# A change to a kernel

A Trainium2 kernel in raw Bass. Each change is traced through the code before it is run; then its result is given, and at the end why.

## The inputs

From the reference program:

~~~python
D_MODEL = 2048
BATCH = 1
SEQ = 256
DEPTH = 1
ML_HEADS = 8
ML_QK_DIM = D_MODEL // 2 // ML_HEADS
ML_V_DIM = D_MODEL // ML_HEADS
ML_QK_WIDTH = ML_HEADS * ML_QK_DIM
ML_WIDTH = ML_HEADS * ML_V_DIM
GATE_SOFTCAP = 15.0
DN_HEADS = 16
DN_HEAD_DIM = D_MODEL // DN_HEADS
DN_WIDTH = DN_HEADS * DN_HEAD_DIM
CONV_WIDTH = 4
CHUNK = 64
NORM_EPS = 1e-6
IN_SIZES = (ML_QK_WIDTH, ML_QK_WIDTH, ML_WIDTH, ML_WIDTH, ML_WIDTH, ML_HEADS, ML_HEADS,
            3 * DN_WIDTH, DN_WIDTH, DN_HEADS, DN_HEADS,
            D_MODEL, D_MODEL)
IN_DIM = sum(IN_SIZES)
OUT_DIM = ML_WIDTH + DN_WIDTH
GRID_W = 64
CTX_LEN = 256
MIX_WIDTH = D_MODEL
DA_HEADS = 8
DA_QK_DIM = 64
DA_V_DIM = 2 * DA_QK_DIM
DA_WIDTH = DA_HEADS * DA_V_DIM
NA_HEADS = 8
NA_HEAD_DIM = 128
NA_WIDTH = NA_HEADS * NA_HEAD_DIM
NA_WIN_ROWS = 8
NA_WIN_COLS = 16
Q_BLOCK = 128
ROPE_BASE = 10000.0
SUBLN_EPS = 1e-5
IN_COLS = 4 * DA_WIDTH + 4 * NA_WIDTH
NA_OFF = 4 * DA_WIDTH
_drawn_inputs = setup_inputs
def setup_inputs(seed=0):
    out = dict(first_inputs(seed))
    for name, value in second_inputs(seed + 1).items():
        if name != "x":
            out[name + "_2"] = value
    return out
def setup_inputs(seed=0):
    import zlib
    import numpy as np
    out = dict(_drawn_inputs(seed))
    spreads = {}
    factors = {'ml_i_bias': 8.0,
     'ml_norm_w': 8.0,
     'dn_norm_w': 4.661,
     'norm_g_2': 8.0,
     'b_mod_2': 4.325,
     'lam_q1_2': 64.0,
     'lam_k1_2': 64.0,
     'lam_q2_2': 6.157,
     'lam_k2_2': 5.509,
     'subln_g_2': 36.472,
     'rpb_2': 8.0,
     'final_g_2': 8.449}
    for name, (base, spread) in spreads.items():
        noise = np.random.default_rng([zlib.crc32(name.encode()), seed]).standard_normal(out[name].shape)
        drawn = base * np.exp(spread * noise) if base else spread * noise
        out[name] = __import__('jax').numpy.asarray(drawn.astype(out[name].dtype))
    for name, factor in factors.items():
        out[name] = (out[name] * factor).astype(out[name].dtype)
    return out
~~~

## The kernel

This version passes the check below. Parts that the changes do not touch are left out, as marked.

~~~python
from collections import namedtuple
from contextlib import ExitStack
import concourse.bass as bass
from concourse import mybir
F32 = mybir.dt.float32
F32R = mybir.dt.float32r
ALU = mybir.AluOpType
ACT = mybir.ActivationFunctionType
AX = mybir.AxisListType.X
T = 256
D = 2048
KT = D // 128
NEG = -1.0e30
KB = 1024
NW, MLW, NG, CV, CC, BM, DNW, SUB, CONV, VCOLS = 0, 16, 32, 48, 64, 80, 128, 129, 130, 322
# ... lines 16 to 27 left out
    for half in range(2):
# ... lines 29 to 32 left out
    for half in range(2):
# ... lines 34 to 59 left out
def end(kind, n):
    return LAST[NUMBER[kind, n]]
class Steps:
    def __init__(self, sem, steps):
        self.sem, self.place, self.count = sem, {s: i for i, s in enumerate(steps)}, 0
        assert len(self.place) == len(steps)
    def at(self, step, k=0):
        return self.sem, k * len(self.place) + self.place[step] + 1
    def inc(self, step, k=0):
        self.count += 1
        assert self.at(step, k)[1] == self.count, (step, k, self.count)
        return self.sem, 1
def timetable():
    plan = {s: [] for s in range(-1, NS)}
    def steps(stage, first, count, rate=1.0):
        for k in range(count):
# ... lines 76 to 87 stand in the diff
            steps("mod", 128 + 18 * g + 2 * i, 1)
        steps("mod", 128 + 18 * g + 17, 1)
    for half in range(2):
        steps(("ml", half), end("mlv", 2 * half + 1) + 1, 7)
# ... lines 92 to 113 left out
def hybrid_program(nc, A, out):
    with ExitStack() as ctx:
        def sb(name, shape, dt=F32):
            return ctx.enter_context(nc.sbuf_tensor(name, shape, dt))
# ... lines 118 to 131 left out
        def pad(n, k):
            return (n, [128, k * 256], F32)
        ident = sb("ident", [128, 128])
        ones = sb("ones", [128, 128])
        mask0 = sb("mask0", [128, 256])
        lmask = sb("lmask", [128, 7, 128])
        perm = sb("perm", [128, 128])
        cosT = sb("cosT", [128, 256])
# ... lines 140 to 148 stand in the diff
        colBe = sb("colBe", [128, 2, 16])
        colNB = sb("colNB", [128, 2, 16])
# ... lines 151 to 169 left out
        U = overlay(32 * KB,
# ... lines 171 to 175 left out
        R = overlay(80 * KB,
                    [("qk", [128, 8, T], F32), ("vv", [128, 4, T], F32),
                     ("yth", [128, 2, 4, T], F32),
                     ("E", [128, 4, 384], F32), ("PT", [128, 4, 384], F32), ("NT", [128, 4, 384], F32),
                     ("NM", [128, 2, 4, 128], F32), ("X", [128, 2, 4, 128], F32),
# ... lines 181 to 189 stand in the diff
                     ("yacc", [128, 2, D], F32)],
                    [("qT", [128, 8, T], F32), ("kT", [128, 8, T], F32), ("vml", [128, 2, D], F32),
                     ("hA", [128, 2, D], F32),
# ... lines 193 to 203 left out
        Z = overlay(16 * KB,
# ... lines 205 to 209 left out
                    [("fg", [128, D], F32), ("gmat", [128, 2, 128], F32)])
        uH, uL, hH, hL = U["uH"], U["uL"], R["hH"], R["hL"]
        oaH, oaL, obH, obL = (U[n] for n in ("oaH", "oaL", "obH", "obL"))
# ... lines 213 to 219 stand in the diff
        OA, qT2, kTaC, vaC, kTbC, vbC = (R[n] for n in ("OA", "qT2", "kTaC", "vaC", "kTbC", "vbC"))
        OB2, SGb, xhat = R["OB2"], R["SGb"], R["xhat"]
        hfin, res, growb = R["hfin"], R["res"], R["growb"]
        wmr, macc, cin, fw = (Z["wm0"], Z["wm1"]), Z["macc"], Z["cin"], Z["fw"]
        E1, E2, att, aT, bias = (Z[n] for n in ("E1", "E2", "att", "aT", "bias"))
        fg, gmat = Z["fg"], Z["gmat"]
        W1, U1, R2 = (E[:, :, 128 * i:128 * i + 128] for i in range(3))
        zth = yth[:, 0, :, :].rearrange("p (a b) t -> p a (b t)", a=2)
        ztmp = yth[:, 1, :, :].rearrange("p (a b) t -> p a (b t)", a=2)
# ... lines 229 to 234 stand in the diff
        out_rows = out.rearrange("b (t p) d -> p (b t) d", p=128)
        rpb = A["rpb_by_offset"]
        mul, add, sub, mx, mn = ALU.mult, ALU.add, ALU.subtract, ALU.max, ALU.min
        def f32(ap):
            return ap.bitcast(F32)
# ... lines 240 to 243 left out
        def half(bank, j):
            return bank[:, 256 * j:256 * j + 256]
        def sem(name):
            return ctx.enter_context(nc.semaphore(name))
        def steps(name, *names):
            return Steps(sem(name), names)
        x_in = [sem(f"x_in{n}") for n in range(4)]
        ident_in, vcol_in, rb_in, wsm_in = (sem(n + "_in") for n in ("ident", "vcol", "rb", "wsm"))
# ... lines 252 to 260 left out
        nx_act = steps("nx_act", "warm", "s0", "s1", "s2", "s3", "sqrt", "x1")
# ... lines 262 to 266 left out
        TU, THB, THA, TCTX, THX, TOA, TOB = 0, 8, 16, 24, 32, 40, 44
        def claim(e, bank, b, freed, *known):
            if bank[b] is not None and bank[b] not in known:
                e.wait_ge(*bank[b])
            bank[b] = freed
# ... lines 272 to 284 left out
        def turn_act(e, base, H, pairs, scale, shift, *free):
            for k in range(pairs):
# ... lines 287 to 290 left out
                for j in range(2):
                    c = 2 * k + j
                    a = e.activation(H[:, c, :], half(SB[k % 4], j), ACT.Identity, scale=scale(c),
                                     bias=shift(c) if shift else 0.0)
                a.then_inc(*tr_act.inc("h", base + k))
                yield
        def turn_dve(e, base, H, L, pairs, scale, shift):
            for k in range(pairs):
# ... lines 299 to 311 left out
                else:
                    for j, name in enumerate(("k", "l")):
                        c = 2 * k + j
# ... lines 315 to 435 stand in the diff
            e.tensor_scalar(colBe[:, :, :], colBe[:, :, :], 1.0, None, add).then_inc(*g_dve.inc("b1"))
            e.wait_ge(*g_dve.at("b1"))
# ... lines 438 to 490 stand in the diff
            e.reciprocal(o, o).then_inc(*says.inc("inv"))
            e.wait_ge(*says.at("inv"))
# ... lines 493 to 521 left out
            e.tensor_scalar(xin[:, 0, :], xin[:, 0, :], st[:, 4:5], None, mul).then_inc(*nx_dve.inc("x0"))
        cond_act = steps("cond_act", "e")
        cond_dve = steps("cond_dve", "a", "r", "s")
        def condition_act(e):
            e.activation(csil[:, :], vcol[:, CV:CV + 32], ACT.Exp, scale=-1.0).then_inc(*cond_act.inc("e"))
            yield
        def condition_dve(e):
# ... lines 529 to 532 left out
            e.reciprocal(csil[:, :], csil[:, :]).then_inc(*cond_dve.inc("r"))
            e.wait_ge(*cond_dve.at("r"))
            e.tensor_tensor(csil[:, :], csil[:, :], vcol[:, CV:CV + 32], mul).then_inc(*cond_dve.inc("s"))
            yield
# ... lines 537 to 556 stand in the diff
            n, kind = divmod(r, 3)
            banks = GB[2 * (r % 2):2 * (r % 2) + 2]
            y, th = yth[:, 0], yth[:, 1]
            e.wait_ge(*slot.at("mm", end("qkv", r)))
            if r == 0:
                e.wait_ge(*init.at("taps"))
            else:
                e.wait_ge(*cv_dve.at("dst", r - 1))
            for j in range(4):
                a = e.activation(y[:, j, :], half(banks[j // 2], j % 2), ACT.Identity,
                                 scale=col(CONV + 144 + 16 * kind + 4 * n + j), bias=0.0)
# ... lines 568 to 573 left out
            if kind < 2:
# ... lines 575 to 582 left out
                for b in range(2):
                    e.activation(sq[:, 2 * b:2 * b + 2, :], SB[2 + b][:, :], ACT.Ln,
                                 bias=eps[:, 0:1]).then_inc(*l2_act.inc(f"ln{b}", m))
# ... lines 586 to 649 left out
        def chain_turns():
# ... lines 651 to 671 stand in the diff
                if h == 0:
                    e.wait_ge(*l2_pool.at("n", 2 * n + 1))
                claim(e, bank, a, qd_dve.at(f"p{h}", n))
                claim(e, bank, a + 1, qd_dve.at(f"p{h}", n), qd_dve.at(f"p{h - 2}", n) if h >= 2 else None)
                e.matmul(SB[a][:, :], qk[:, 4 + h, 0:128], qk[:, h::4, :], start=True, stop=True, skip_group_check=True)
                e.matmul(SB[a + 1][:, 0:256], qk[:, 4 + h, 128:256], qk[:, h::4, 128:256], start=True, stop=True,
                         skip_group_check=True).then_inc(*qd_pe.inc(f"k{h}", n))
# ... lines 679 to 717 left out
            for h in range(4):
                m = e.matmul(SB[0][:, 128 * h:128 * h + 128], XT[:, 0, h, :], vt[:, 0, h, :], start=True, stop=True,
                             skip_group_check=True)
# ... lines 721 to 724 left out
            for h in range(4):
                m = e.matmul(SB[1][:, 128 * h:128 * h + 128], NT[:, h, 128:256], W1[:, h, :], start=True, stop=True,
                             skip_group_check=True)
# ... lines 728 to 731 left out
            for h in range(4):
                m = e.matmul(SB[2][:, 128 * h:128 * h + 128], XT[:, 1, h, :], R2[:, h, :], start=True, stop=True,
                             skip_group_check=True)
            m.then_inc(*qd_pe.inc("u", n))
            claim(e, bank, 3, qd_dve.at("o0", n))
            for h in range(4):
                m = e.matmul(SB[3][:, 128 * h:128 * h + 128], PT[:, h, 0:128], U1[:, h, :], start=True, stop=True,
                             skip_group_check=True)
            m.then_inc(*qd_pe.inc("o0", n))
            yield
            e.wait_ge(*qd_dve.at("U2", n))
            claim(e, bank, 0, qd_dve.at("o1", n))
            for h in range(4):
                o = SB[0][:, 128 * h:128 * h + 128]
                e.matmul(o, PT[:, h, 128:256], U1[:, h, :], start=True, stop=False, skip_group_check=True)
                m = e.matmul(o, PT[:, h, 256:384], U2[:, h, :], start=False, stop=True, skip_group_check=True)
# ... lines 748 to 759 stand in the diff
            for i in range(2):
                e.wait_ge(*qd_pe.at(f"x{i}", n))
                e.activation(X[:, i], SB[2 * i][:, :], ACT.Copy).then_inc(*qd_act.inc(f"x{i}", n))
            yield
            for turn in chain_turns():
                for i, s, l in turn:
                    b = 2 ** l
                    if s == "z" and i:
                        e.wait_ge(*qd_pe.at(f"z{l}1", n))
# ... lines 769 to 781 left out
            e.wait_ge(*qd_pe.at("o1", n))
# ... lines 783 to 789 left out
            e.activation(r, r, ACT.Ln, scale=1.0 / 128, bias=eps[:, 0:1]).then_inc(*qd_act.inc("ln", n))
            e.wait_ge(*qd_act.at("ln", n))
# ... lines 792 to 812 stand in the diff
                a, b = (SB[0], SB[1]) if h % 2 == 0 else (SB[2], SB[3])
                e.wait_ge(*qd_pe.at(f"k{h}", n))
                if h == 0:
                    e.wait_ge(*qd_act.at("E", n))
# ... lines 817 to 838 left out
            be = [colBe[:, i, 4 * n:4 * n + 4].unsqueeze(2).to_broadcast([128, 4, 128]) for i in range(2)]
# ... lines 840 to 842 left out
            e.wait_ge(*qd_pe.at("r", n))
            e.tensor_tensor(R2, four(SB[1]), vt[:, 1], add).then_inc(*qd_dve.inc("R", n))
            yield
            e.wait_ge(*qd_pe.at("u", n))
            e.tensor_tensor(U2[:, :, :], four(SB[2]), be[1], mul).then_inc(*qd_dve.inc("U2", n))
# ... lines 848 to 850 left out
            for i, b in ((0, 3), (1, 0)):
                e.tensor_tensor(OB[:, i, 512 * n:512 * n + 512].rearrange("p (h c) -> p h c", h=4), four(SB[b]),
# ... lines 853 to 858 stand in the diff
            e.wait_ge(*qd_dve.at("p3", n))
# ... lines 860 to 902 left out
        gb_act, yb_dve = steps("gb_act", "t0", "t1"), steps("yb_dve", "y0", "y1")
        def gate_b_act(e, n, banks):
            if n:
                e.wait_ge(*yb_dve.at("y1", n - 1))
            else:
                e.wait_ge(*tr_dve.at("l", THB + 7))
            for i in range(2):
                e.activation(thb[:, i, :], banks[i][:, :], ACT.Tanh, scale=0.5).then_inc(*gb_act.inc(f"t{i}", n))
        def out_b_dve(e, n, banks):
            e.wait_ge(*gb_act.at("t1", n))
            for i in range(2):
                e.scalar_tensor_tensor(out=yacc[:, i, 512 * n:512 * n + 512], in0=thb[:, i, :], scalar=1.0,
                                       in1=banks[i][:, :], op0=add, op1=mul).then_inc(*yb_dve.inc(f"y{i}", n))
# ... lines 916 to 922 stand in the diff
            if kind == "mlv":
                return vml[:, j, 512 * m:512 * m + 512]
            return (qT if kind == "mlq" else kT)[:, 4 * m + 2 * j:4 * m + 2 * j + 2, :]
        def ml_copy_act(e, kind, m, banks):
            e.activation(ml_to(kind, m, 0), banks[0][:, :], ACT.Copy).then_inc(*ml_act.inc("c", ML[kind, m]))
        def ml_copy_dve(e, kind, m, banks):
            e.tensor_copy(ml_to(kind, m, 1), banks[1][:, :]).then_inc(*ml_dve.inc("c", ML[kind, m]))
        def ml_pe(e, bank, hf):
            for k in range(5):
# ... lines 932 to 939 stand in the diff
                    v = [vml[:, i, 256 * h:256 * h + 256] for i in range(2)]
                    e.wait_ge(*mq_dve.at("p", h))
                    claim(e, bank, 2, mv_dve.at("d0", h))
                    claim(e, bank, 3, mv_dve.at("d1", h))
                    for o, l, r, a, b in ((SB[2][:, 0:256], p[:, 0:128], v[0], True, True),
# ... lines 945 to 949 left out
                        m = e.matmul(o, l, r, start=a, stop=b, skip_group_check=True)
                    m.then_inc(*mv_pe.inc("o", h))
# ... lines 952 to 963 stand in the diff
                if k:
                    h = 4 * hf + k - 1
# ... lines 966 to 969 left out
                if k < 4:
                    h = 4 * hf + k
                    e.wait_ge(*mq_dve.at("e", h))
                    e.activation(Em[:, h % 2, :], Em[:, h % 2, :], ACT.Exp).then_inc(*mq_act.inc("x", h))
# ... lines 974 to 978 left out
            e.activation(s, s, ACT.Exp, scale=-0.5).then_inc(*mn_act.inc("rs", hf))
            yield
        def mlstm_dve(e, hf):
            for k in range(5):
# ... lines 983 to 987 left out
                        e.tensor_copy(den[:, i, h:h + 1], SB[2 + i][:, 256:257]).then_inc(*mv_dve.inc(f"d{i}", h))
# ... lines 989 to 1004 stand in the diff
            a, b = 4 * hf, 4 * hf + 4
# ... lines 1006 to 1010 left out
            e.scalar_tensor_tensor(out=x, in0=d, scalar=-1.0, in1=d, op0=mul, op1=mx).then_inc(*mn_dve.inc("ab", hf))
            e.wait_ge(*mn_dve.at("ab", hf))
            e.tensor_tensor(x, x, colEn[:, :, a:b], mx).then_inc(*mn_dve.inc("mx", hf))
            e.wait_ge(*mn_dve.at("mx", hf))
# ... lines 1015 to 1305 left out
        KC = {(u.kind, u.n): k for k, u in enumerate(
# ... lines 1307 to 1836 left out
        def _(e):
# ... lines 1838 to 1843 left out
            stages = {"u": turn_dve(e, TU, uH, uL, 8, lambda c: col(NW + c), None), "gates": gates_dve(e),
# ... lines 1845 to 1856 left out
            for s in range(NS):
# ... lines 1858 to 1860 left out
                take_turns(stages, s)
# ... lines 1862 to 1875 stand in the diff
                if s == end("ga", 0):
                    gate_a_pool(e)
                if s == end("sb", 1):
# ... lines 1879 to 1881 left out
        def _(e):
            bank = [None] * 4
            e.wait_ge(ident_in, 16)
            stages = {"u": turn_pe(e, bank, TU, xin, 8, nx_dve.at("x0"), nx_act.at("x1")), "gates": gates_pe(e, bank),
# ... lines 1886 to 1900 left out
def _constants(np):
    f = np.float32
    ident = np.eye(128, dtype=f)
    s, t = np.arange(128)[:, None], np.arange(256)[None, :]
    mask0 = np.where(t < s, f(NEG), f(0)).astype(f)
# ... lines 1906 to 1925 left out
def kernel(**inputs):
# ... lines 1927 to 1934 left out
    arrays["c_vcol"] = np.ascontiguousarray(np.concatenate([
# ... lines 1936 to 1946 stand in the diff
    off = np.arange(64)[None, :] - np.arange(64)[:, None] + 15
    wide = np.pad(a["rpb_2"][0], ((0, 0), (0, 0), (48, 48)))
    arrays["rpb_by_offset"] = np.ascontiguousarray(wide[:, :, off + 48])
# ... lines 1950 to 1959 left out
~~~

## The check

Each version is built for the chip and then run in the instruction-level simulator with its race detector on. The run must end, and the outputs must be finite and agree with the reference within bounds. A version can fail by a data race, a semaphore race, a deadlock, NaN or inf, wrong values, a read of memory that it has not written, or a refusal by the build. The simulator fills memory that was never written with NaN and refuses most reads of bytes that still belong to an earlier tile.

## Change 1, to the kernel above

~~~diff
--- before.py
+++ after.py
@@ -76,12 +76,13 @@
             plan[first + int(k / rate)].append(stage)
     steps("u", -1, 3, 100)
     steps("u", 0, 5)
-    steps("gates", 5, 23, 1.0)
+    steps("gates", 5, 13, 1.0)
     steps("cond", 60, 2)
     for k in range(12):
         steps(("cv", k), end("qkv", k), 9 if k % 3 < 2 else 6)
     for n in range(4):
-        steps(("quad", n), end("qkv", 3 * n + 2) + 6, 27, 1.2)
+        steps(("quad", n), end("qkv", 3 * n + 2) + 6, 1)
+        steps(("quad", n), end("qkv", 3 * n + 2) + 7, 27, 1.2)
     steps("hb", end("dnz", 3) + 2, 8, 1.2)
     for g in range(12):
         for i in range(8):
@@ -140,9 +141,7 @@
         sinT = sb("sinT", [128, 256])
         nmask = sb("nmask", [128, 64])
         vcol = sb("vcol", [128, VCOLS])
-        rb = sb("rb", [16, 4])
-        rowG = sb("rowG", [16, 256])
-        rowM = sb("rowM", [8, 256])
+        rb = sb("rb", [128, 4])
         colA = sb("colA", [128, 2, 8])
         colEn = sb("colEn", [128, 2, 8])
         colG = sb("colG", [128, 2, 16])
@@ -181,9 +180,9 @@
                      ("XT", [128, 2, 4, 128], F32), ("Yp", [128, 2, 4, 128], F32),
                      ("vt", [128, 2, 4, 128], F32), ("U2", [128, 4, 128], F32),
                      ("sq", [128, 4, T], F32), ("OB", [128, 2, D], F32)],
-                    [pad("p8", 20), ("s_junk", [128, D], F32), ("wsm", [128, KT, 48], F32),
-                     ("wsH", [128, KT, 48], F32R), ("wsL", [128, KT, 48], F32R),
-                     ("gsm", [128, 2, 48], F32), ("rw", [16, 14, 256], F32)],
+                    [pad("p8", 20), ("wsm", [128, KT, 48], F32), ("wsH", [128, KT, 128], F32R),
+                     ("wsL", [128, KT, 128], F32R), ("rw", [128, 12, 256], F32)],
+                    [pad("p9", 31), ("s_junk", [128, D], F32)],
                     [pad("p1", 64), ("xin", [128, 2, D], F32)],
                     [("hH", [128, KT, T], F32R), ("hL", [128, KT, T], F32R), pad("p2", 16),
                      ("thb", [128, 2, 512], F32), ("tmp", [128, 2, 512], F32), pad("p3", 8),
@@ -213,7 +212,7 @@
         kTaX, vaX, kTbX, vbX = (U[n] for n in ("kTaX", "vaX", "kTbX", "vbX"))
         qk, vv, yth, E, PT, NT, NM = (R[n] for n in ("qk", "vv", "yth", "E", "PT", "NT", "NM"))
         X, XT, Yp, vt, U2, sq, OB = (R[n] for n in ("X", "XT", "Yp", "vt", "U2", "sq", "OB"))
-        s_junk, wsm, wsH, wsL, gsm, rw, xin = (R[n] for n in ("s_junk", "wsm", "wsH", "wsL", "gsm", "rw", "xin"))
+        s_junk, wsm, wsH, wsL, rw, xin = (R[n] for n in ("s_junk", "wsm", "wsH", "wsL", "rw", "xin"))
         thb, yacc = R["thb"], R["yacc"]
         qT, kT, vml, hA, mth, mtmp, Em, PTm = (R[n] for n in ("qT", "kT", "vml", "hA", "mth", "mtmp", "Em", "PTm"))
         hres, tha = R["hres"], R["tha"]
@@ -229,6 +228,8 @@
         GB = [ctx.enter_context(nc.psum_tensor(f"GB{i}", [128, 512], F32)) for i in range(4)]
         SB = [ctx.enter_context(nc.psum_tensor(f"SB{i}", [128, 512], F32)) for i in range(4)]
         h1d = nc.dram_tensor("h1_spill", [128, 2, D], F32).ap()
+        rowGd = nc.dram_tensor("decay_rows", [16, 256], F32).ap()
+        rowMd = nc.dram_tensor("maximum_rows", [8, 256], F32).ap()
         weights = {n: A[k].rearrange("a (kt p) c -> p (a kt) c", p=128) for n, k in (
             ("w_in", "w_in"), ("w_out", "w_out"), ("w_in2", "w_in_2"), ("w_out2", "w_out_2"), ("w_mod", "w_mod_2"))}
         x_rows = A["x"].rearrange("b (t p) d -> p (b t) d", p=128)
@@ -315,121 +316,95 @@
                         e.scalar_tensor_tensor(out=L[:, c, :], in0=half(SB[k % 4], j), scalar=scale(c),
                                                in1=f32(H[:, c, :]), op0=mul, op1=sub).then_inc(*tr_dve.inc(name, base + k))
                 yield
-        g_pe = steps("g_pe", "g", "t0", "t1", "t2", "tc")
-        g_act = steps("g_act", "wsH", "g0", "g1", "be", "ti", "tf", "me", "ml", "E", "de", "dl", "A")
-        g_dve = steps("g_dve", "wsL", "b1", "b2", "be", "rb", "ta", "ti", "tf",
-                      "ma", "mb", "mq", "mc", "ms", "mr", "mp", "mo", "f", "B", "A", "M", "rowM", "x",
-                      "da", "db", "dq", "dc", "ds", "dr", "dp", "do", "sp", "na", "g", "rowG",
-                      "colA", "colEn", "colG")
+        IG, FG, EG, BG, AG = slice(0, 8), slice(32, 40), slice(64, 72), slice(64, 80), slice(96, 112)
+        TT, SS, IP, YY, WW, CC_, LL, FF, BB, MM, QQ, GB_ = range(12)
+        zero = steps("zero", "H", "Q", "L")
+        g_pe = steps("g_pe", "g", "tb", "tc")
+        g_act = steps("g_act", "H0", "H1", "t", "gb", "ip", "be", "me", "ml", "A", "E")
+        g_dve = steps("g_dve", "L0", "L1", "rb", "s", "sa", "ma", "b1", "b2", "be", "mb", "mq", "mc", "ms", "mr", "mp", "mo",
+                      "f", "B", "sp", "na", "g", "rowG", "a", "M", "rowM", "x", "colA", "colEn", "colG")
+        rows_out = sem("rows_out")
+        def spread(ap, k):
+            return ap[:, :, 64 * k:64 * k + 64].rearrange("p t (g c) -> p t g c", g=2)[:, :, :, 0:8 + 8 * k]
+        def dense(ap, k):
+            return ap[:, :, 16 * k:16 + 32 * k].rearrange("p t (g c) -> p t g c", g=2)
         def gates_pe(e, bank):
             yield
-            e.wait_ge(*g_dve.at("wsL"))
+            e.wait_ge(*g_dve.at("L1"))
             e.wait_ge(*tr_dve.at("l", TU + 7))
-            for i in range(2):
-                claim(e, bank, i, g_act.at(f"g{i}"))
-                n = 0
-                for k in range(KT):
-                    for a, w in ((uH, wsH), (uL, wsH), (uH, wsL)):
-                        m = e.matmul(SB[i][:, 0:48], a[:, k, 128 * i:128 * i + 128], w[:, k, :],
-                                     start=n == 0, stop=n == 3 * KT - 1, skip_group_check=True)
-                        n += 1
+            claim(e, bank, 0, g_dve.at("sa"))
+            for k in range(KT):
+                for n, (a, w) in enumerate(((uH, wsH), (uL, wsH), (uH, wsL))):
+                    m = e.matmul(SB[0][:, 0:256], w[:, k, :], a[:, k, :], start=k == 0 and n == 0,
+                                 stop=k == KT - 1 and n == 2, skip_group_check=True)
             m.then_inc(*g_pe.inc("g"))
             yield
             yield
-            yield
-            e.wait_ge(*g_act.at("g1"))
-            for b, (c, n, freed) in enumerate(((0, 8, g_act.at("ti")), (8, 8, g_act.at("tf")), (32, 16, g_dve.at("ta")))):
-                claim(e, bank, b, freed, g_act.at("g0"), g_act.at("g1"))
-                for i in range(2):
-                    m = e.transpose(SB[b][0:n, 128 * i:128 * i + 128], gsm[:, i, c:c + n], ident[:, :])
-                m.then_inc(*g_pe.inc(f"t{b}"))
-            for _ in range(18):
-                yield
+            e.wait_ge(*g_act.at("gb"))
+            claim(e, bank, 1, g_act.at("be"))
+            for i in range(2):
+                m = e.transpose(SB[1][:, 16 * i:16 * i + 16], rw[BG, GB_, 128 * i:128 * i + 128], ident[BG, BG])
+            m.then_inc(*g_pe.inc("tb"))
+            for _ in range(9):
+                yield
+            e.wait_ge(*g_act.at("E"))
+            e.wait_ge(*zero.at("Q"))
             claim(e, bank, 3, g_dve.at("colG"))
-            e.wait_ge(*g_dve.at("rowG"))
-            e.wait_ge(*g_act.at("E"))
-            for i in range(2):
-                e.transpose(SB[3][:, 16 * i:16 * i + 8], rw[0:8, 9, 128 * i:128 * i + 128], ident[0:8, 0:8])
-                e.transpose(SB[3][:, 32 + 16 * i:40 + 16 * i], rw[0:8, 11, 128 * i:128 * i + 128], ident[0:8, 0:8])
-                m = e.transpose(SB[3][:, 64 + 16 * i:80 + 16 * i], rowG[:, 128 * i:128 * i + 128], ident[0:16, 0:16])
+            for i in range(2):
+                m = e.transpose(SB[3][:, 128 * i:128 * i + 128], rw[:, QQ, 128 * i:128 * i + 128], ident[:, :])
             m.then_inc(*g_pe.inc("tc"))
             yield
         def gates_act(e):
             e.wait_ge(wsm_in, 16)
-            e.activation(wsH[:, :, :], wsm[:, :, :], ACT.Copy).then_inc(*g_act.inc("wsH"))
-            yield
+            e.wait_ge(*zero.at("H"))
+            for k in range(2):
+                e.activation(spread(wsH, k), dense(wsm, k), ACT.Copy).then_inc(*g_act.inc(f"H{k}"))
+            yield
+            yield
+            e.wait_ge(*g_dve.at("rb"))
             e.wait_ge(*g_pe.at("g"))
-            for i in range(2):
-                e.activation(gsm[:, i, :], SB[i][:, 0:48], ACT.Copy).then_inc(*g_act.inc(f"g{i}"))
-            yield
-            yield
-            e.wait_ge(*g_act.at("g1"))
-            e.activation(colBe[:, :, :], gsm[:, :, 16:32], ACT.Exp, scale=-1.0).then_inc(*g_act.inc("be"))
-            yield
-            e.wait_ge(*g_dve.at("rb"))
-            e.wait_ge(*g_pe.at("t1"))
-            e.activation(rw[0:8, 0, :], SB[0][0:8, 0:256], ACT.Tanh, scale=1.0 / 15.0, bias=rb[0:8, 0:1]).then_inc(*g_act.inc("ti"))
-            e.activation(rw[0:8, 1, :], SB[1][0:8, 0:256], ACT.Tanh, scale=1.0 / 15.0, bias=rb[0:8, 1:2]).then_inc(*g_act.inc("tf"))
-            yield
-            yield
+            e.activation(rw[:, TT, :], SB[0][:, 0:256], ACT.Tanh, scale=1.0 / 15.0, bias=rb[:, 0:1]).then_inc(*g_act.inc("t"))
+            e.activation(rw[BG, GB_, :], SB[0][BG, 0:256], ACT.Copy).then_inc(*g_act.inc("gb"))
+            e.wait_ge(*g_act.at("t"))
+            e.activation(rw[FG, IP, :], rw[IG, TT, :], ACT.Copy, scale=15.0).then_inc(*g_act.inc("ip"))
+            yield
+            e.wait_ge(*g_pe.at("tb"))
+            e.activation(colBe[:, :, :], SB[1][:, 0:32].rearrange("p (i n) -> p i n", i=2), ACT.Exp,
+                         scale=-1.0).then_inc(*g_act.inc("be"))
             e.wait_ge(*g_dve.at("ma"))
-            e.activation(rw[0:8, 3, :], rw[0:8, 3, :], ACT.Exp, scale=-1.0).then_inc(*g_act.inc("me"))
+            e.activation(rw[:, YY, :], rw[:, YY, :], ACT.Exp, scale=-1.0).then_inc(*g_act.inc("me"))
+            yield
             yield
             yield
             e.wait_ge(*g_dve.at("mb"))
-            e.activation(rw[0:8, 5, :], rw[0:8, 4, :], ACT.Ln).then_inc(*g_act.inc("ml"))
+            e.activation(rw[:, CC_, :], rw[:, WW, :], ACT.Ln).then_inc(*g_act.inc("ml"))
+            e.activation(rb[:, 3:4], rb[:, 3:4], ACT.Exp).then_inc(*g_act.inc("A"))
+            yield
             yield
             yield
             yield
             e.wait_ge(*g_dve.at("x"))
-            e.activation(rw[0:8, 11, :], rw[0:8, 11, :], ACT.Exp, scale=-1.0).then_inc(*g_act.inc("E"))
-            yield
-            yield
-            yield
-            yield
-            e.wait_ge(*g_dve.at("da"))
-            e.activation(rw[:, 3, :], rw[:, 3, :], ACT.Exp, scale=-1.0).then_inc(*g_act.inc("de"))
-            yield
-            yield
-            e.wait_ge(*g_dve.at("db"))
-            e.activation(rw[:, 5, :], rw[:, 4, :], ACT.Ln).then_inc(*g_act.inc("dl"))
-            yield
+            e.wait_ge(*zero.at("Q"))
+            e.activation(rw[EG, QQ, :], rw[FG, BB, :], ACT.Exp, scale=-1.0).then_inc(*g_act.inc("E"))
+            yield
+        def gates_dve(e):
+            def r(k):
+                return rw[:, k, :]
+            e.wait_ge(*zero.at("L"))
+            for k in range(2):
+                e.wait_ge(*g_act.at(f"H{k}"))
+                e.tensor_tensor(spread(wsL, k), dense(wsm, k), f32(spread(wsH, k)), sub).then_inc(*g_dve.inc(f"L{k}"))
             e.wait_ge(rb_in, 16)
-            e.activation(rb[:, 3:4], rb[:, 3:4], ACT.Exp).then_inc(*g_act.inc("A"))
-            yield
-            yield
-            yield
-            yield
-        def log1p_dve(e, t, r, x, dst):
-            a, b, c = r(3), r(4), r(5)
-            e.scalar_tensor_tensor(out=a, in0=x, scalar=-1.0, in1=x, op0=mul, op1=mx).then_inc(*g_dve.inc(t + "a"))
-            yield
-            yield
-            e.wait_ge(*g_act.at(t + "e"))
-            e.tensor_scalar(b, a, 1.0, None, add).then_inc(*g_dve.inc(t + "b"))
-            yield
-            yield
-            e.wait_ge(*g_act.at(t + "l"))
-            e.tensor_scalar(dst, b, 1.0, None, ALU.is_equal).then_inc(*g_dve.inc(t + "q"))
-            e.wait_ge(*g_dve.at(t + "q"))
-            e.tensor_tensor(c, c, dst, add).then_inc(*g_dve.inc(t + "c"))
-            e.wait_ge(*g_dve.at(t + "c"))
-            e.scalar_tensor_tensor(out=dst, in0=b, scalar=-1.0, in1=dst, op0=add, op1=add).then_inc(*g_dve.inc(t + "s"))
-            e.wait_ge(*g_dve.at(t + "s"))
-            e.reciprocal(dst, dst).then_inc(*g_dve.inc(t + "r"))
-            yield
-            e.wait_ge(*g_dve.at(t + "r"))
-            e.tensor_tensor(c, c, dst, mul).then_inc(*g_dve.inc(t + "p"))
-            e.wait_ge(*g_dve.at(t + "p"))
-            e.tensor_tensor(dst, c, a, mul).then_inc(*g_dve.inc(t + "o"))
-        def gates_dve(e):
-            def r8(k):
-                return rw[0:8, k, :]
-            def r16(k):
-                return rw[:, k, :]
-            e.wait_ge(*g_act.at("wsH"))
-            e.tensor_tensor(wsL[:, :, :], wsm[:, :, :], f32(wsH[:, :, :]), sub).then_inc(*g_dve.inc("wsL"))
-            yield
+            e.tensor_scalar(rb[:, 0:1], rb[:, 0:1], 1.0 / 15.0, None, mul).then_inc(*g_dve.inc("rb"))
+            yield
+            yield
+            e.wait_ge(*g_act.at("t"))
+            e.tensor_scalar(r(SS), r(TT), 15.0, None, mul).then_inc(*g_dve.inc("s"))
+            e.wait_ge(*g_dve.at("s"))
+            e.wait_ge(*g_act.at("gb"))
+            e.tensor_scalar(rw[AG, SS, :], SB[0][AG, 0:256], rb[AG, 2:3], None, add).then_inc(*g_dve.inc("sa"))
+            e.wait_ge(*g_dve.at("sa"))
+            e.scalar_tensor_tensor(out=r(YY), in0=r(SS), scalar=-1.0, in1=r(SS), op0=mul, op1=mx).then_inc(*g_dve.inc("ma"))
             yield
             yield
             e.wait_ge(*g_act.at("be"))
@@ -438,53 +413,63 @@
             e.reciprocal(colBe[:, :, :], colBe[:, :, :]).then_inc(*g_dve.inc("b2"))
             e.wait_ge(*g_dve.at("b2"))
             e.tensor_scalar(colNB[:, :, :], colBe[:, :, :], -1.0, None, mul).then_inc(*g_dve.inc("be"))
-            yield
-            e.wait_ge(rb_in, 16)
-            e.tensor_scalar(rb[:, 0:2], rb[:, 0:2], 1.0 / 15.0, None, mul).then_inc(*g_dve.inc("rb"))
-            e.wait_ge(*g_pe.at("t2"))
-            e.tensor_scalar(r16(2), SB[2][0:16, 0:256], rb[:, 2:3], None, add).then_inc(*g_dve.inc("ta"))
-            e.wait_ge(*g_act.at("ti"))
-            e.tensor_scalar(r8(0), r8(0), 15.0, None, mul).then_inc(*g_dve.inc("ti"))
-            e.wait_ge(*g_act.at("tf"))
-            e.tensor_scalar(r8(1), r8(1), 15.0, None, mul).then_inc(*g_dve.inc("tf"))
-            yield
-            e.wait_ge(*g_dve.at("tf"))
-            yield from log1p_dve(e, "m", r8, r8(1), r8(6))
+            e.wait_ge(*g_act.at("me"))
+            e.tensor_scalar(r(WW), r(YY), 1.0, None, add).then_inc(*g_dve.inc("mb"))
+            yield
+            yield
+            e.wait_ge(*g_act.at("ml"))
+            e.tensor_scalar(r(LL), r(WW), 1.0, None, ALU.is_equal).then_inc(*g_dve.inc("mq"))
+            e.wait_ge(*g_dve.at("mq"))
+            e.tensor_tensor(r(CC_), r(CC_), r(LL), add).then_inc(*g_dve.inc("mc"))
+            e.wait_ge(*g_dve.at("mc"))
+            e.scalar_tensor_tensor(out=r(LL), in0=r(WW), scalar=-1.0, in1=r(LL), op0=add, op1=add).then_inc(*g_dve.inc("ms"))
+            e.wait_ge(*g_dve.at("ms"))
+            e.reciprocal(r(LL), r(LL)).then_inc(*g_dve.inc("mr"))
+            yield
+            e.wait_ge(*g_dve.at("mr"))
+            e.tensor_tensor(r(CC_), r(CC_), r(LL), mul).then_inc(*g_dve.inc("mp"))
+            e.wait_ge(*g_dve.at("mp"))
+            e.tensor_tensor(r(LL), r(CC_), r(YY), mul).then_inc(*g_dve.inc("mo"))
+            yield
             e.wait_ge(*g_dve.at("mo"))
-            e.scalar_tensor_tensor(out=r8(7), in0=r8(1), scalar=0.0, in1=r8(6), op0=mn, op1=sub).then_inc(*g_dve.inc("f"))
+            e.scalar_tensor_tensor(out=rw[FG, FF, :], in0=rw[FG, SS, :], scalar=0.0, in1=rw[FG, LL, :], op0=mn,
+                                   op1=sub).then_inc(*g_dve.inc("f"))
             e.wait_ge(*g_dve.at("f"))
-            e.tensor_tensor_scan(out=r8(8), data0=r8(7), data1=r8(7), initial=0.0, op0=add,
+            e.tensor_tensor_scan(out=rw[FG, BB, :], data0=rw[FG, FF, :], data1=rw[FG, FF, :], initial=0.0, op0=add,
                                  op1=ALU.bypass).then_inc(*g_dve.inc("B"))
-            yield
-            e.wait_ge(*g_dve.at("B"))
-            e.tensor_tensor(r8(9), r8(0), r8(8), sub).then_inc(*g_dve.inc("A"))
-            e.wait_ge(*g_dve.at("A"))
-            e.tensor_tensor_scan(out=r8(10), data0=r8(9), data1=r8(9), initial=0.0, op0=mx,
-                                 op1=ALU.bypass).then_inc(*g_dve.inc("M"))
-            e.wait_ge(*g_dve.at("M"))
-            e.tensor_scalar(rowM[:, :], r8(10), -1.0, None, mul).then_inc(*g_dve.inc("rowM"))
-            e.tensor_tensor(r8(11), r8(8), r8(10), add).then_inc(*g_dve.inc("x"))
-            yield
-            yield
-            yield
-            yield from log1p_dve(e, "d", r16, r16(2), r16(12))
-            e.wait_ge(*g_dve.at("do"))
-            e.scalar_tensor_tensor(out=r16(12), in0=r16(2), scalar=0.0, in1=r16(12), op0=mx, op1=add).then_inc(*g_dve.inc("sp"))
+            e.scalar_tensor_tensor(out=rw[AG, FF, :], in0=rw[AG, SS, :], scalar=0.0, in1=rw[AG, LL, :], op0=mx,
+                                   op1=add).then_inc(*g_dve.inc("sp"))
             e.wait_ge(*g_act.at("A"))
             e.tensor_scalar(rb[:, 3:4], rb[:, 3:4], -1.0, None, mul).then_inc(*g_dve.inc("na"))
             e.wait_ge(*g_dve.at("na"))
-            e.tensor_scalar(r16(12), r16(12), rb[:, 3:4], None, mul).then_inc(*g_dve.inc("g"))
+            e.tensor_scalar(rw[AG, FF, :], rw[AG, FF, :], rb[AG, 3:4], None, mul).then_inc(*g_dve.inc("g"))
+            yield
             e.wait_ge(*g_dve.at("g"))
-            e.tensor_tensor_scan(out=rowG[:, :], data0=r16(12), data1=r16(12), initial=0.0, op0=add,
+            e.wait_ge(*zero.at("Q"))
+            e.tensor_tensor_scan(out=rw[AG, QQ, :], data0=rw[AG, FF, :], data1=rw[AG, FF, :], initial=0.0, op0=add,
                                  op1=ALU.bypass).then_inc(*g_dve.inc("rowG"))
-            yield
+            e.wait_ge(*g_act.at("ip"))
+            e.tensor_tensor(rw[FG, QQ, :], rw[FG, IP, :], rw[FG, BB, :], sub).then_inc(*g_dve.inc("a"))
+            e.wait_ge(*g_dve.at("a"))
+            e.tensor_tensor_scan(out=rw[FG, MM, :], data0=rw[FG, QQ, :], data1=rw[FG, QQ, :], initial=0.0, op0=mx,
+                                 op1=ALU.bypass).then_inc(*g_dve.inc("M"))
+            e.wait_ge(*g_dve.at("M"))
+            e.tensor_scalar(rw[FG, IP, :], rw[FG, MM, :], -1.0, None, mul).then_inc(*g_dve.inc("rowM"))
+            e.tensor_tensor(rw[FG, BB, :], rw[FG, BB, :], rw[FG, MM, :], add).then_inc(*g_dve.inc("x"))
             yield
             yield
             e.wait_ge(*g_pe.at("tc"))
-            s3 = SB[3][:, 0:96].rearrange("p (a i n) -> p a i n", a=3, i=2)
-            e.tensor_copy(colA[:, :, :], s3[:, 0, :, 0:8]).then_inc(*g_dve.inc("colA"))
-            e.tensor_copy(colEn[:, :, :], s3[:, 1, :, 0:8]).then_inc(*g_dve.inc("colEn"))
-            e.tensor_copy(colG[:, :, :], s3[:, 2, :, :]).then_inc(*g_dve.inc("colG"))
+            s3 = SB[3][:, 0:256].rearrange("p (i n) -> p i n", i=2)
+            e.tensor_copy(colA[:, :, :], s3[:, :, FG]).then_inc(*g_dve.inc("colA"))
+            e.tensor_copy(colEn[:, :, :], s3[:, :, EG]).then_inc(*g_dve.inc("colEn"))
+            e.tensor_copy(colG[:, :, :], s3[:, :, AG]).then_inc(*g_dve.inc("colG"))
+            yield
+        def gates_pool(e):
+            for _ in range(10):
+                yield
+            e.wait_ge(*g_dve.at("rowM"))
+            e.dma_start(rowGd, rw[AG, QQ, :]).then_inc(rows_out, 16)
+            e.dma_start(rowMd, rw[FG, IP, :]).then_inc(rows_out, 16)
             yield
         def newton_dve(e, says, o, v, w, root):
             e.wait_ge(*root)
@@ -537,20 +522,21 @@
         cv_act = steps("cv_act", "y", "t")
         cv_dve = steps("cv_dve", *[f"{j}{sh}" for j in range(4) for sh in (1, 2, 3)], "dst")
         l2_pe, l2_act, l2_pool = steps("l2_pe", "s"), steps("l2_act", "sq", "ln0", "ln1", "ex"), steps("l2_pool", "n")
-        qd_pe = steps("qd_pe", "tv0", "tv1", "rg0", "rg1", "k0", "k1", "k2", "k3", "x0", "x1",
+        qd_pe = steps("qd_pe", "tv0", "tv1", "k0", "k1", "k2", "k3", "x0", "x1",
                       *[f"{'yzt'[k % 3]}{k // 3 + 1}{i}" for m in range(18) for i, k in ((0, m), (1, m - 1)) if 0 <= k < 17],
                       "w", "r", "u", "o0", "o1")
         qd_act = steps("qd_act", "vt0", "vt1", "E", "x0", "x1",
                        *[f"{'yzt'[k % 3]}{k // 3 + 1}{i}" for m in range(18) for i, k in ((0, m), (1, m - 1))
                          if 0 <= k < 17 and (k % 3 == 2 or (k % 3 == 1 and i == 1))],
                        "W", "q", "ln", "rs")
-        qd_dve = steps("qd_dve", "e1", "e3", "p0", "p1", "p2", "p3",
+        qd_dve = steps("qd_dve", "ea", "eb", "p0", "p1", "p2", "p3",
                        *[f"{'yzt'[k % 3]}{k // 3 + 1}{i}" for m in range(18) for i, k in ((0, m), (1, m - 1))
                          if 0 <= k < 17 and (k % 3 == 0 or (k % 3 == 1 and i == 0))],
                        "U", "R", "U2", "o0", "o1")
         qd_pool = steps("qd_pool", "m0", "a0", "m1", "a1", "n10", "n11",
                         *[f"{s}{k // 3 + (1 if s == 'f' else 2)}{i}" for m in range(18) for i, k in ((0, m), (1, m - 1))
                           if 0 <= k < 17 and k % 3 == 0 for s in ("fn" if k < 15 else "f")])
+        rowG_in, rowM_in = sem("rowG_in"), [sem(f"rowM_in{b}") for b in range(2)]
         def taken(kind, n):
             return vv[:, :, :] if kind == 2 else qk[:, 4 * kind:4 * kind + 4, :]
         def conv_act(e, r):
@@ -651,21 +637,13 @@
             for m in range(18):
                 yield [(i, "yzt"[k % 3], k // 3 + 1) for i, k in ((0, m), (1, m - 1)) if 0 <= k < 17]
         def quad_pe(e, bank, n):
+            yield
             e.wait_ge(*cv_dve.at("dst", 3 * n + 2))
             for i in range(2):
                 claim(e, bank, i, qd_act.at(f"vt{i}", n))
                 for h in range(4):
                     m = e.transpose(SB[i][:, 128 * h:128 * h + 128], vv[:, h, 128 * i:128 * i + 128], ident[:, :])
                 m.then_inc(*qd_pe.inc(f"tv{i}", n))
-            if n == 0:
-                e.wait_ge(*g_dve.at("rowG"))
-            for b in range(2):
-                claim(e, bank, 2 + b, qd_dve.at(f"e{2 * b + 1}", n))
-                for j in range(2):
-                    h = 4 * n + 2 * b + j
-                    m = e.matmul(half(SB[2 + b], j), ident[0:16, h:h + 1].to_broadcast([16, 128]), rowG[:, :],
-                                 start=True, stop=True, skip_group_check=True)
-                m.then_inc(*qd_pe.inc(f"rg{b}", n))
             yield
             for h in range(4):
                 a = 0 if h % 2 == 0 else 2
@@ -748,12 +726,13 @@
             m.then_inc(*qd_pe.inc("o1", n))
             yield
         def quad_act(e, n):
+            yield
             for i in range(2):
                 e.wait_ge(*qd_pe.at(f"tv{i}", n))
                 if i == 0 and n:
                     e.wait_ge(*qd_dve.at("R", n - 1))
                 e.activation(vt[:, i], SB[i][:, :], ACT.Copy).then_inc(*qd_act.inc(f"vt{i}", n))
-            e.wait_ge(*qd_dve.at("e3", n))
+            e.wait_ge(*qd_dve.at("eb", n))
             e.activation(E[:, :, :], E[:, :, :], ACT.Exp).then_inc(*qd_act.inc("E", n))
             for _ in range(4):
                 yield
@@ -792,21 +771,20 @@
             e.activation(r, r, ACT.Exp, scale=-0.5).then_inc(*qd_act.inc("rs", n))
             yield
         def quad_dve(e, n):
+            yield
             if n == 0:
                 e.wait_ge(*g_dve.at("colG"))
                 e.wait_ge(mask_in, 16)
-            else:
-                e.wait_ge(*qd_dve.at("o1", n - 1))
-            for b in range(2):
-                e.wait_ge(*qd_pe.at(f"rg{b}", n))
-                for j in range(2):
-                    h = 2 * b + j
-                    g0, g1 = (colG[:, i, 4 * n + h:4 * n + h + 1] for i in range(2))
-                    s = half(SB[2 + b], j)
-                    e.scalar_tensor_tensor(out=E[:, h, 0:256], in0=s, scalar=g0, in1=mask0[:, :], op0=sub, op1=add)
-                    v = e.scalar_tensor_tensor(out=E[:, h, 256:384], in0=s[:, 128:256], scalar=g1,
-                                               in1=mask0[:, 0:128], op0=sub, op1=add)
-                v.then_inc(*qd_dve.inc(f"e{2 * b + 1}", n))
+            e.wait_ge(rowG_in, 16 * (n + 1))
+            for h in range(4):
+                v = e.scalar_tensor_tensor(out=E[:, h, 256:384], in0=E[:, h, 128:256],
+                                           scalar=colG[:, 1, 4 * n + h:4 * n + h + 1], in1=mask0[:, 0:128], op0=sub, op1=add)
+            v.then_inc(*qd_dve.inc("ea", n))
+            e.wait_ge(*qd_dve.at("ea", n))
+            for h in range(4):
+                v = e.scalar_tensor_tensor(out=E[:, h, 0:256], in0=E[:, h, 0:256],
+                                           scalar=colG[:, 0, 4 * n + h:4 * n + h + 1], in1=mask0[:, :], op0=sub, op1=add)
+            v.then_inc(*qd_dve.inc("eb", n))
             yield
             sc = 128.0 ** -0.5
             for h in range(4):
@@ -853,6 +831,13 @@
                                 r[:, i, :].unsqueeze(2).to_broadcast([128, 4, 128]), mul).then_inc(*qd_dve.inc(f"o{i}", n))
             yield
         def quad_pool(e, n):
+            if n == 0:
+                e.wait_ge(rows_out, 32)
+                e.wait_ge(*g_dve.at("colG"))
+            else:
+                e.wait_ge(*qd_dve.at("o1", n - 1))
+            e.dma_start(E[:, :, 0:256], rowGd[4 * n:4 * n + 4, :].partition_broadcast(128)).then_inc(rowG_in, 16)
+            yield
             yield
             yield
             yield
@@ -916,7 +901,7 @@
         ml_act, ml_dve = steps("ml_act", "c"), steps("ml_dve", "c")
         ML = {(kind, m): k for k, (kind, m) in enumerate(
             (u.kind, u.n) for u in UNITS if u.kind in ("mlq", "mlk", "mlv"))}
-        mq_pe, mq_act, mq_dve = steps("mq_pe", "s"), steps("mq_act", "x"), steps("mq_dve", "e", "p")
+        mq_pe, mq_act, mq_dve = steps("mq_pe", "s"), steps("mq_act", "x"), steps("mq_dve", "ea", "e", "p")
         mv_pe, mv_act, mv_dve = steps("mv_pe", "o"), steps("mv_act", "q0", "q1"), steps("mv_dve", "d0", "d1")
         mn_act, mn_dve = steps("mn_act", "ln", "rs"), steps("mn_dve", "ab", "mx", "inv", "s1", "s2", "x", "h0", "h1")
         def ml_to(kind, m, j):
@@ -932,8 +917,6 @@
                 if k == 0:
                     e.wait_ge(*ml_act.at("c", 4 * hf + 3))
                     e.wait_ge(*ml_dve.at("c", 4 * hf + 3))
-                    if hf == 0:
-                        e.wait_ge(*g_dve.at("rowM"))
                 if k:
                     h = 4 * hf + k - 1
                     p = PTm[:, h % 2]
@@ -952,12 +935,18 @@
                 if k < 4:
                     h = 4 * hf + k
                     claim(e, bank, 0, mq_dve.at("p", h), mq_dve.at("p", h - 1) if k else None)
-                    claim(e, bank, 1, mq_dve.at("e", h))
                     e.matmul(SB[0][:, 0:256], kT[:, h, 0:128], qT[:, h, :], start=True, stop=True, skip_group_check=True)
                     e.matmul(SB[0][:, 256:384], kT[:, h, 128:256], qT[:, h, 128:256], start=True, stop=True,
-                             skip_group_check=True)
-                    e.matmul(SB[1][:, 0:256], ident[0:8, h:h + 1].to_broadcast([8, 128]), rowM[:, :], start=True,
-                             stop=True, skip_group_check=True).then_inc(*mq_pe.inc("s", h))
+                             skip_group_check=True).then_inc(*mq_pe.inc("s", h))
+                yield
+        def mlstm_pool(e, hf):
+            for k in range(4):
+                h = 4 * hf + k
+                if h >= 2:
+                    e.wait_ge(*mq_dve.at("p", h - 2))
+                else:
+                    e.wait_ge(*yb_dve.at("y1", 3))
+                e.dma_start(Em[:, h % 2, 0:256], rowMd[h:h + 1, :].partition_broadcast(128)).then_inc(rowM_in[h % 2], 16)
                 yield
         def mlstm_act(e, hf):
             for k in range(5):
@@ -989,16 +978,16 @@
                 if k < 4:
                     h = 4 * hf + k
                     m = Em[:, h % 2]
-                    if h >= 2:
-                        e.wait_ge(*mq_dve.at("p", h - 2))
-                    e.wait_ge(*mq_pe.at("s", h))
-                    e.scalar_tensor_tensor(out=m[:, 0:256], in0=SB[1][:, 0:256], scalar=colA[:, 0, h:h + 1],
-                                           in1=mask0[:, :], op0=add, op1=add)
-                    e.scalar_tensor_tensor(out=m[:, 256:384], in0=SB[1][:, 128:256], scalar=colA[:, 1, h:h + 1],
-                                           in1=mask0[:, 0:128], op0=add, op1=add).then_inc(*mq_dve.inc("e", h))
+                    e.wait_ge(rowM_in[h % 2], 16 * (h // 2 + 1))
+                    e.scalar_tensor_tensor(out=m[:, 256:384], in0=m[:, 128:256], scalar=colA[:, 1, h:h + 1],
+                                           in1=mask0[:, 0:128], op0=add, op1=add).then_inc(*mq_dve.inc("ea", h))
+                    e.wait_ge(*mq_dve.at("ea", h))
+                    e.scalar_tensor_tensor(out=m[:, 0:256], in0=m[:, 0:256], scalar=colA[:, 0, h:h + 1],
+                                           in1=mask0[:, :], op0=add, op1=add).then_inc(*mq_dve.inc("e", h))
                     if h >= 2:
                         e.wait_ge(*mv_dve.at("d1", h - 2))
                     e.wait_ge(*mq_act.at("x", h))
+                    e.wait_ge(*mq_pe.at("s", h))
                     e.scalar_tensor_tensor(out=PTm[:, h % 2, :], in0=SB[0][:, 0:384], scalar=128.0 ** -0.5, in1=m,
                                            op0=mul, op1=mul).then_inc(*mq_dve.inc("p", h))
                 yield
@@ -1862,14 +1851,20 @@
             last_dve(e)
         @block.gpsimd
         def _(e):
+            e.memset(f32(wsH[:, :, :]), 0.0).then_inc(*zero.inc("H"))
+            e.memset(rw[:, QQ, :], 0.0).then_inc(*zero.inc("Q"))
             for dst, name, done in ((mask0[:, :], "c_mask0", mask_in), (lmask[:, :, :], "c_lmask", lmask_in),
                                     (perm[:, :], "c_perm", perm_in), (cosT[:, :], "c_cos", cos_in),
                                     (sinT[:, :], "c_sin", sin_in), (nmask[:, :], "c_nmask", nmask_in),
                                     (lamr[:, :, :], "c_lam", lam_in)):
                 e.dma_start(dst, A[name]).then_inc(done, 16)
+            e.wait_ge(*nx_act.at("s3"))
+            e.memset(f32(wsL[:, :, :]), 0.0).then_inc(*zero.inc("L"))
             stages = {"mod": modulate_pool(e), "ctx": context_pool(e), "h1": h1_spill_pool(e), "attb": attend_b_pool(e),
                       "ob": gated_b_pool(e)}
+            stages["gates"] = gates_pool(e)
             stages.update({("cv", r): conv_pool(e, r) for r in range(12)})
+            stages.update({("ml", hf): mlstm_pool(e, hf) for hf in range(2)})
             stages.update({("quad", n): quad_pool(e, n) for n in range(4)})
             take_turns(stages, -1)
             for s in range(NS):
@@ -1936,11 +1931,11 @@
         cols(a["norm_w"], 16), cols(a["ml_norm_w"], 16), cols(a["norm_g_2"], 16), cols(a["c_2"], 16),
         cols(a["c_ctx_2"], 16), cols(a["b_mod_2"], 48), cols(a["dn_norm_w"], 1), cols(a["subln_g_2"], 1),
         cols(a["dn_conv_w"], 192)], axis=1))
-    rb = np.zeros((16, 4), np.float32)
+    rb = np.zeros((128, 4), np.float32)
     rb[0:8, 0] = a["ml_i_bias"][0]
-    rb[0:8, 1] = a["ml_f_bias"][0]
-    rb[:, 2] = a["dn_dt_bias"][0]
-    rb[:, 3] = a["dn_a_log"][0]
+    rb[32:40, 0] = a["ml_f_bias"][0]
+    rb[96:112, 2] = a["dn_dt_bias"][0]
+    rb[96:112, 3] = a["dn_a_log"][0]
     arrays["c_rb"] = rb
     arrays["c_lam"] = np.ascontiguousarray(
         np.stack([a[n][0] for n in ("lam_q1_2", "lam_k1_2", "lam_q2_2", "lam_k2_2")])[None])
~~~

### Trace

1. Hunks in order.
- Plan: gates 23→13 steps; each quad gains one early step.
- `rb` becomes 128 rows; `rowG`, `rowM` leave SBUF.
- Overlay R: `wsH`, `wsL` widen to 128 columns, `rw` is `[128, 12, 256]`, `s_junk` moves to 31 KiB.
- DRAM tensors `rowGd`, `rowMd`.
- Gate stages rewritten with rows at 0, 32, 64, 96; semaphores `zero`, `g_*`, `rows_out`; banks SB0, SB1, SB3.
- Quad: the `rg` matmuls into SB2/SB3 become a DMA into E (`rowG_in`), with `ea`, `eb`.
- mLSTM: the SB1 matmul becomes a DMA into `Em` (`rowM_in`), with a new `ea`.
- Pool start: memsets and new stages. Host: layout of `c_rb`.

2. Overlay R, in KiB. E 20–26, PT 26–32, NT 32–38, NM 38–42, X 42–46, XT 46–50, Yp 50–54. New branch: `wsm` 20–23, `wsH` 23–31, `wsL` 31–39, `rw` 39–51. `s_junk` covers 31–39, exactly `wsL`. Can the `wsL` memset hit live scratch? The pool first runs `e.wait_ge(*nx_act.at("s3"))`, the last of the square sums. `wsH` and row QQ (49–50) lie outside `s_junk`, and `xin` starts at 64. No collision. SBUF use outside the overlay falls by the two removed row tensors.

3. Weight columns. `spread(.,0)` names columns 0–7 and 32–39, fed from `wsm` 0–15; `spread(.,1)` names 64–79 and 96–111, fed from 16–47. That is the old split: i, f, beta, decay. The other columns of both tensors are zeroed: ACT waits `zero.at("H")`, DVE waits `zero.at("L")`, PE waits `L1`, which follows both H copies. The memset goes through an fp32 view of an F32R tensor; the Trainium skill does not say that this is refused, so a small build doubt remains.

4. Gate matmul. Output is 128 partitions by 256 columns, 1 KiB of SB0; 48 matmuls, one start, one stop. Readers: ACT `t` and `gb`, then DVE `sa`. Could ACT and DVE meet in that bank? The Trainium skill's PSUM page makes that an error even for two reads. DVE waits `t` before `s` and `gb` before `sa`, and `ip` reads SBUF. The claim frees SB0 at `sa`, the last reader. Closed.

5. Arithmetic by row. `rb` column 0 holds i bias at 0–7 and f bias at 32–39, divided by 15 before `t`, which waits `rb`. `ip` is 15·tanh, moved 0→32. `sa` replaces rows 96–111 by raw plus dt bias before `ma`. LL is log1p(exp(-|s|)); `f` is min(s,0)−LL, `sp` is max(s,0)+LL, `g` scales by −exp(a_log). Unused rows see zeros or bounded values, so logs and reciprocals stay finite. The increments match the lists: L0, L1, rb, s, sa, ma, b1, b2, be, mb, mq … x, colA, colEn, colG on DVE; H0, H1, t, gb, ip, be, me, ml, A, E on ACT. Every DVE result used by the next DVE instruction has a wait between; `x` overwrites BB after `a` has read it.

6. Operand rules. All two-input DVE instructions use equal start partitions (FG with FG, AG with AG), so the different-quadrant hazard is absent. Starts are 0, 32, 64, 96. The beta transpose takes rows 64–79 with `ident[BG, BG]`, an identity block on the same partitions. The final transpose reads all of QQ: zeros from `zero.Q`, FG from `a`, EG from `E`, AG from `rowG`. PE waits `E`, and `E` waits `x`, which is later than `a` and `rowG`. Every byte is written.

7. Gate steps, first at 5. DVE: 5 L, 7 s/sa/ma, 9 be/mb, 11 mq–mr, 12 mo, 13 f–g, 14 rowG–x, 16 `tc` wait. ACT: 5, 7, 8 (be, me), 11 (ml, A), 15 (E). PE: 6 g, 8 tb, then nine yields, so `tc` at 17. Pool: 15. DVE at 16 therefore waits for PE one step later. Does PE need later DVE work to get there? `tc` itself needs only `E`, `zero.Q` and SB3. Other PE work at 16–17 stands in left-out lines. No cycle appears in print.

8. DMA of the rows. Pool waits `rowM`, later than `rowG` on the same counter, then sends both with 16 each to `rows_out`. Two DMAs share the semaphore: the skill's DMA page warns of intermediate values, but the only wait is 32, the complete total. Quad 0 takes it before reading `rowGd`; pool reads `rowMd` later in its own order. It also comes before quad 0's tiles reuse `rw`.

9. Quad E. For n = 0 the DMA overwrites `wsm` and part of `wsH`; pool waits `colG`, which follows `tc`, which follows `g`. For n = 1, 2, 3 it waits `o1` of n−1, after PE's last U1 read. DVE waits 16(n+1): 16, 32, 48, 64, with one DMA in flight at a time. `ea` reads columns 128–255 and writes 256–383; a wait precedes `eb`, which overwrites 0–255. ACT waits `eb`. The old `o1` wait on DVE is implied by `rowG_in`. Can pool wait on an `o1` whose own pool steps come later? Quad n now runs to about +28, the next starts at its own +6; a spacing of 22 or more suffices. Unit lengths are left out.

10. `Em`. h = 0, 1 wait `yb_dve` y1 of 3; h ≥ 2 waits `p` of h−2, the last reader of that half. Each `rowM_in[h % 2]` has one DMA in flight; targets 16, 32, 48, 64 for h = 0, 2, 4, 6. `ea` then `e` are separated by a wait, ACT waits `e`, and `p` waits both `x` and `mq_pe` `s`. SB0 stays claimed to `p`; SB1 is no longer touched here. The offset of `Em` is left out.

11. Shapes. `rowGd[4n:4n+4, :]` broadcast gives [128, 4, 256], the shape of `E[:, :, 0:256]`. By the same reading, `rowMd[h:h+1, :]` gives [128, 1, 256] against a destination of [128, 256]. Element counts agree; whether a unit dimension is refused, the Trainium skill does not say. It remains the second build doubt.

12. Removed waits: `g_dve.at("rowG")` in `quad_pe` and `at("rowM")` in `ml_pe` belonged to removed matmuls; the `rowG` wait in `gates_pe` is covered by `E` (step 6). The SB2, SB3 and SB1 claims went with them; the `k` claims still protect the quad banks.

13. Weighing: no certain fault was found. The riskiest new access is the E broadcast over the weight bytes and previous U1; `e.wait_ge(*g_dve.at("colG"))` and the `o1` wait close it. Residual doubts are the unit dimension, the fp32 view memset, and the one-step-late `tc`. The forecast is a pass.

Verdict before the run: it passes the check (chance of passing: 73 in 100).

### Result

The version passed the check. It also gave the right result on a Trainium2 chip.

## Why change 1 passed

A near version failed with a semaphore race:

~~~text
SemaphoreRace: DVE (I-5829) waits for semaphore $163 rowM_in >= 16, which can be met by Pool (I-8356) (incremented it to 16) and also by Pool (I-8358) (incremented it to 32): on hardware the wait may pass after either.
~~~

From that version to this one:

~~~diff
--- before.py
+++ after.py
@@ -537,5 +537,5 @@
                         *[f"{s}{k // 3 + (1 if s == 'f' else 2)}{i}" for m in range(18) for i, k in ((0, m), (1, m - 1))
                           if 0 <= k < 17 and k % 3 == 0 for s in ("fn" if k < 15 else "f")])
-        rowG_in, rowM_in = sem("rowG_in"), sem("rowM_in")
+        rowG_in, rowM_in = sem("rowG_in"), [sem(f"rowM_in{b}") for b in range(2)]
         def taken(kind, n):
             return vv[:, :, :] if kind == 2 else qk[:, 4 * kind:4 * kind + 4, :]
@@ -947,5 +947,5 @@
                 else:
                     e.wait_ge(*yb_dve.at("y1", 3))
-                e.dma_start(Em[:, h % 2, 0:256], rowMd[h:h + 1, :].partition_broadcast(128)).then_inc(rowM_in, 16)
+                e.dma_start(Em[:, h % 2, 0:256], rowMd[h:h + 1, :].partition_broadcast(128)).then_inc(rowM_in[h % 2], 16)
                 yield
         def mlstm_act(e, hf):
@@ -979,5 +979,5 @@
                     h = 4 * hf + k
                     m = Em[:, h % 2]
-                    e.wait_ge(rowM_in, 16 * (h + 1))
+                    e.wait_ge(rowM_in[h % 2], 16 * (h // 2 + 1))
                     e.scalar_tensor_tensor(out=m[:, 256:384], in0=m[:, 128:256], scalar=colA[:, 1, h:h + 1],
                                            in1=mask0[:, 0:128], op0=add, op1=add).then_inc(*mq_dve.inc("ea", h))
~~~

The near version broke at the new broadcast of the maximum row into `Em`. Up to two of these DMAs may be in flight: heads 0 and 1 both wait only `yb_dve.at("y1", 3)`, and head h from 2 on waits `mq_dve.at("p", h - 2)`, which leaves the DMA of head h − 1 unordered against it.

In the near version all heads counted on one `rowM_in`, and DVE waited `16 * (h + 1)`. The message says that a wait for 16 can be met by I-8356, which brings the count to 16, and also by I-8358, which brings it to 32. These are the DMAs of heads 0 and 1, the first two that count on `rowM_in`. The DMA skill page gives the chip's reason: increments of two DMAs in flight mix, so 16 does not prove that the first one landed.

The line that holds is `rowM_in = ... [sem(f"rowM_in{b}") for b in range(2)]`, with the wait `16 * (h // 2 + 1)`. On one semaphore the next DMA is that of head h + 2. It waits `p` of h, and on DVE `p` of h is issued after the `rowM_in` wait of h. So each semaphore has one DMA in flight, with targets 16, 32, 48, 64. The rule comes from the message and the skill page.

The trace in hindsight. The forecast was right. Step 10 decided it: "Each `rowM_in[h % 2]` has one DMA in flight", with targets 16, 32, 48, 64 for heads 0, 2, 4, 6, recounts correctly, as does 16, 32, 48, 64 for `rowG_in` in step 9.

Step 13 ranked the E broadcast as riskiest, while the near version broke at `Em`.

The run settles the fp32-view memset of step 3, the unit dimension of step 11 and the one-step-late `tc` of step 7. Steps 7, 9 and 10 rested partly on left-out lines: the other PE work, the unit lengths and the offset of `Em`.

To carry over. When a matmul broadcast is replaced by DMAs into alternating buffers, count how many DMAs can be in flight on each semaphore; give each buffer its own semaphore, and check that the next DMA on it waits for something issued after the earlier wait, or for the full count of the earlier DMA.
